# A change to a kernel

A Trainium2 kernel in raw Bass. Each change is traced through the code before it is run; then its result is given, and at the end why.

## The inputs

From the reference program:

~~~python
D_MODEL = 2048
BATCH = 1
SEQ = 256
DEPTH = 2
DEC_BATCH = 1
DEC_SEQ = 64
PAST_LEN = 256
CHUNK = 64
N_A = (DEPTH + 1) // 2
N_C = DEPTH // 2
EPS = 1e-6
RET_HEADS = 8
RET_DK = 128
RET_DV = 128
RET_WIDTH = RET_HEADS * RET_DV
POOL_WINDOWS = (2, 4, 8, 16)
POOL_GROUPS = 4
POOL_WIDTH = D_MODEL // 2
POOL_GROUP_DIM = POOL_WIDTH // POOL_GROUPS
POOL_BUF = max(POOL_WINDOWS) - 1
IN_A = 2 * RET_HEADS * RET_DK + 2 * RET_WIDTH + POOL_WIDTH
ML_HEADS = 8
ML_DK = 128
ML_DV = 256
ML_QK = ML_HEADS * ML_DK
ML_V = ML_HEADS * ML_DV
ML_CONV = 4
IN_C = 2 * ML_QK + 2 * ML_V + 2 * ML_HEADS
D_FF = 5632
FFN_CONV = 3
kernel_name = 'streaming_retention_pool_mlstm_convffn'
_drawn_inputs = setup_inputs
def setup_inputs(seed: int = 0) -> dict:
    key = jax.random.key(seed)
    ks = iter(jax.random.split(key, 40))
    nrm = lambda shape, scale: scale * jax.random.normal(next(ks), shape, jnp.float32)
    return {
        'x_prompt': nrm((BATCH, SEQ, D_MODEL), 1.0),
        'x_sample': nrm((DEC_BATCH, DEC_SEQ, D_MODEL), 1.0),
        'state_ret': nrm((N_A, DEC_BATCH, RET_HEADS, RET_DK, RET_DV), 0.3),
        'cache_pool': nrm((N_A, DEC_BATCH, POOL_BUF, POOL_WIDTH), 1.0),
        'state_mlstm_C': nrm((N_C, DEC_BATCH, ML_HEADS, ML_DK, ML_DV), 0.3),
        'state_mlstm_n': nrm((N_C, DEC_BATCH, ML_HEADS, ML_DK), 0.3),
        'state_mlstm_m': nrm((N_C, DEC_BATCH, ML_HEADS), 1.0),
        'cache_mlstm_conv': nrm((N_C, DEC_BATCH, ML_CONV - 1, 2 * ML_QK), 1.0),
        'cache_ffn_conv': nrm((DEPTH, DEC_BATCH, FFN_CONV - 1, D_FF), 1.0),
        'norm_mix': 1.0 + nrm((DEPTH, D_MODEL), 0.02),
        'norm_ffn': 1.0 + nrm((DEPTH, D_MODEL), 0.02),
        'norm_final': 1.0 + nrm((D_MODEL,), 0.02),
        'w_in_a': nrm((N_A, D_MODEL, IN_A), D_MODEL ** -0.5),
        'w_pool': nrm((N_A, POOL_GROUPS, POOL_GROUP_DIM, POOL_GROUP_DIM), POOL_GROUP_DIM ** -0.5),
        'pool_scale': 1.0 + nrm((N_A, POOL_WIDTH), 0.1),
        'w_out_a': nrm((N_A, RET_WIDTH + POOL_WIDTH, D_MODEL), (RET_WIDTH + POOL_WIDTH) ** -0.5),
        'w_in_c': nrm((N_C, D_MODEL, IN_C), D_MODEL ** -0.5),
        'conv_c_w': nrm((N_C, ML_CONV, 2 * ML_QK), 0.5),
        'conv_c_b': nrm((N_C, 2 * ML_QK), 0.01),
        'b_i': nrm((N_C, ML_HEADS), 0.1),
        'b_f': jnp.linspace(3.0, 6.0, ML_HEADS, dtype=jnp.float32)[None, :] + nrm((N_C, ML_HEADS), 0.1),
        'ml_norm': 1.0 + nrm((N_C, ML_V), 0.02),
        'w_out_c': nrm((N_C, ML_V, D_MODEL), ML_V ** -0.5),
        'w_up': nrm((DEPTH, D_MODEL, D_FF), D_MODEL ** -0.5),
        'w_gate': nrm((DEPTH, D_MODEL, D_FF), D_MODEL ** -0.5),
        'ffn_conv_w': nrm((DEPTH, FFN_CONV, D_FF), 0.6),
        'ffn_conv_b': nrm((DEPTH, D_FF), 0.01),
        'w_down': nrm((DEPTH, D_FF, D_MODEL), D_FF ** -0.5),
    }
def setup_inputs(seed=0):
    import zlib
    import numpy as np
    out = dict(_drawn_inputs(seed))
    spreads = {}
    factors = {'norm_final': 2.91, 'ml_norm': 7.11, 'ffn_conv_b': 7.157}
    for name, (base, spread) in spreads.items():
        noise = np.random.default_rng([zlib.crc32(name.encode()), seed]).standard_normal(out[name].shape)
        drawn = base * np.exp(spread * noise) if base else spread * noise
        out[name] = __import__('jax').numpy.asarray(drawn.astype(out[name].dtype))
    for name, factor in factors.items():
        out[name] = (out[name] * factor).astype(out[name].dtype)
    return out
~~~

## The kernel

This version passes the check below. Parts that the changes do not touch are left out, as marked.

~~~python
from contextlib import ExitStack, contextmanager
import numpy as np
import concourse.bass as bass
from concourse import mybir
F32 = mybir.dt.float32
F32R = mybir.dt.float32r
ALU = mybir.AluOpType
ACT = mybir.ActivationFunctionType
P = 128
D_MODEL, SEQ, DEC_SEQ, PAST_LEN = 2048, 256, 64, 256
T = SEQ + DEC_SEQ
HEADS, DK = 8, 128
RET_DV, ML_DV = 128, 256
# ... lines 14 to 19 left out
RING = 4
UK, UM = 4, 2
UW = UK * UM * P
WIDE_LO = 512 - T
FIRST = 2 * UM * P
AHEAD = RING - 1
U_HEADS = 0
U_POOL = U_HEADS + HEADS * 8
U_OUTA = U_POOL + POOL_GROUPS * 4
U_FFN0 = U_OUTA + KT // UM * 4
FFN_UNITS = FT // UM * 8 + KT // UM * FT // UK
U_ML = U_FFN0 + FFN_UNITS
U_GATES = U_ML + 4
GATE_UNITS = 2
U_OUTC = U_ML + GATE_UNITS + HEADS * 12
U_FFN1 = U_OUTC + KT // UM * 4
UNITS = U_FFN1 + FFN_UNITS
# ... lines 37 to 49 left out
        self.at, self.width = {}, 0
    def add(self, name, width):
        self.at[name] = (self.width, width)
# ... lines 53 to 67 left out
class Count:
    def __init__(self, sem):
        self.sem, self.base, self.n, self.i, self.per = sem, 0, 0, None, 0
    def inc(self, ins):
        ins.then_inc(self.sem, 1)
        self.n += 1
    def value(self):
        known = self.base + self.n
        return known if self.i is None else self.i * self.per + known
# ... lines 77 to 88 left out
class Unit:
    def __init__(self, first, i=None, per=0):
        assert per % RING == 0
        self.first, self.i, self.per = first, i, per
        self.slot = first % RING
    def plus(self, k):
        return Unit(self.first + k, self.i, self.per)
    def number(self, add=0):
        return self.first + add if self.i is None else self.i * self.per + (self.first + add)
    def turn(self, scale, add):
        known = self.first // RING * scale + add
        return known if self.i is None else self.i * (self.per // RING * scale) + known
    @property
    def exists(self):
        return self.first < UNITS
def trunk_kernel(nc, x_in, weights, w_pool_in, cols_in, consts_in, ret_tables_in, ret_state_in, ml_state_in,
                 y_out, ret_out, pool_out, c_out, m_out, conv_out, ffn_out, m_scratch):
    with ExitStack() as ctx:
        def sb(name, width, dt=F32, parts=P):
            return ctx.enter_context(nc.sbuf_tensor(name, [parts, width], dt))
        def sem(name):
            return ctx.enter_context(nc.semaphore(name))
# ... lines 111 to 113 left out
        w_hi, w_lo = sb("w_hi", RING * UW, F32R), sb("w_lo", RING * UW, F32R)
# ... lines 115 to 117 left out
        sq_sum, sq_one = sb("sq_sum", T), sb("sq_one", T)
# ... lines 119 to 137 left out
        first_sq = work[:, heads_only + 6 * T:heads_only + 6 * T + 16 * T]
# ... lines 139 to 155 left out
        QE = 3 + SEQ + 3 + DEC_SEQ
        QW = QE - 3
        TP = 3 * P
        QP = SEQ + 3 + P
        VW = ML_DV + 1
        qk_ext = piece(2 * QE, restart=True)
        qk_pad, qk_tanh = piece(2 * QP), piece(2 * QW)
        qk = qk_pad.rearrange("p (m t) -> p m t", m=2)[:, :, 0:QW]
        conv_rows = piece(16 * 2 * 3)
        g_rows, g_pair, g_tok = piece(TP), piece(TP), piece(TP)
# ... lines 166 to 171 left out
        iw_b, q_iw = piece(DEC_SEQ), piece(P)
        kw_tok = piece(TP)
        vm_pad, vm_tok = piece(2 * TP), piece(3 * VW)
# ... lines 175 to 189 left out
        def first_part(k):
            return slice(k * FIRST, (k + 1) * FIRST)
# ... lines 192 to 202 left out
        mk_blocks = blocks_kv[:, 0:TP].rearrange("p (n s a) -> p n s a", n=3, s=4)
        mv_blocks = blocks_kv.rearrange("p (e n s a) -> p e n s a", e=2, n=3, s=4)
        h_blocks = num_sq.rearrange("p (n e f a) -> p e n f a", n=3, e=2, f=4)
        k_rows = kw_tok.rearrange("p (n c) -> p n c", n=3)
        v_rows = vm_tok.rearrange("p (n c) -> p n c", n=3)[:, :, 0:ML_DV].rearrange("p n (e c) -> p e n c", e=2)
# ... lines 208 to 212 left out
        def two(ap, width=T):
            return ap.rearrange("p (m t) -> p m t", m=2)
# ... lines 215 to 218 left out
        def high(ap, t):
            return ap[:, bass.ds(t * 2 * T, T)]
        def low(ap, t):
            return ap[:, bass.ds(t * 2 * T + T, T)]
        def highs(ap, t):
            return two(ap[:, bass.ds(t * 2 * T, 4 * T)], 2 * T)[:, :, 0:T]
        def lows(ap, t):
            return two(ap[:, bass.ds(t * 2 * T, 4 * T)], 2 * T)[:, :, T:2 * T]
# ... lines 227 to 233 left out
        gb = ctx.enter_context(nc.psum_tensor("gb", [P, 4, 512], F32))
        ab = ctx.enter_context(nc.psum_tensor("ab", [P, 4, 512], F32))
        rt_halves = ab[:, 3, 0:HALF], ab[:, 2, 0:HALF]
        def bank(b, m):
            return gb[:, 2 * b + m, 0:T]
        def banks(b):
            return gb[:, 2 * b:2 * b + 2, 0:T]
        def lows_of(b):
            return gb[:, 2 * b:2 * b + 2, T:T + WIDE_LO]
        left_bank = ab[:, 1, :].rearrange("p (u c) -> p u c", u=2)
        def both(ap):
            return ap.unsqueeze(1).to_broadcast([P, 2, T])
        def sems(text):
            return [sem(name) for name in text.split()]
# ... lines 248 to 253 stand in the diff
            "mix_loaded cols_loaded con_loaded w_pool_loaded ret_table_loaded ret_s0_loaded c_loaded")
        ret_stored, c_stored, y_stored, rows_stored = sems("ret_stored c_stored y_stored rows_stored")
        hi_ready, lo_ready, unit_used, pair_taken = sems("hi_ready lo_ready unit_used pair_taken")
        a_hi_ready, a_ready, sq_done, pool_step = sems("a_hi_ready a_ready sq_done pool_step")
        norm_sum, norm_std, rt_ready = sems("norm_sum norm_std rt_ready")
        first_squares, first_sum, last_added, last_squares, z_ready, rt_half = sems(
            "first_squares first_sum last_added last_squares z_ready rt_half")
        dve_step, = sems("dve_step")
        qk_raw, qk_ready, ret_intra, v_tok_ready, ret_state, mix_ready = sems(
            "qk_raw qk_ready ret_intra v_tok_ready ret_state mix_ready")
        ret_scores, ret_summed, ret_sq_sum = sems("ret_scores ret_summed ret_sq_sum")
        v_turned, v_tok_act, k_turned, k_tok_ready, k_tok_act, gate_ready = sems(
            "v_turned v_tok_act k_turned k_tok_ready k_tok_act gate_ready")
        gate_tanh, ret_sq, ret_std, mix_hi = sems("gate_tanh ret_sq ret_std mix_hi")
        b_ready, = sems("b_ready")
        pooled_ready, pool_summed, pool_hi = sems("pooled_ready pool_summed pool_hi")
        conv_ready, up_ready, f_ready, gelu_ready, up_hi = sems("conv_ready up_ready f_ready gelu_ready up_hi")
        gates_dve, gates_act, gates_turned, gates_tok = sems(
            "gates_dve gates_act gates_turned gates_tok")
        rows_in_dram, m_loaded = sems("rows_in_dram m_loaded")
        qk_conv, qk_tanh_ready, qk_silu, late_ready, iw_ready, dw_ready, ml_intra, vm_tok_ready = sems(
            "qk_conv qk_tanh_ready qk_silu late_ready iw_ready dw_ready ml_intra vm_tok_ready")
        mk_turned, mk_tok_ready, mk_tok_act, vm_tok_act, h_placed, h_placed_act = sems(
            "mk_turned mk_tok_ready mk_tok_act vm_tok_act h_placed h_placed_act")
        ml_scores, vm_turned, ml_summed, num_sq_ready, ml_state, ml_var, ml_std, ml_rs = sems(
            "ml_scores vm_turned ml_summed num_sq_ready ml_state ml_var ml_std ml_rs")
        h_ready, h_turned, o_tanh_ready, ml_y, ml_y_hi, ml_b_ready = sems(
            "h_ready h_turned o_tanh_ready ml_y ml_y_hi ml_b_ready")
        y_ready, y_ready_pool, rt_copied, last_half = sems(
            "y_ready y_ready_pool rt_copied last_half")
        gate_scaled, left_summed, left_turned, left_placed, left_added, squares_before = sems(
            "gate_scaled left_summed left_turned left_placed left_added squares_before")
        def ffn_blocks(unit0, pair0):
            out, f = [], 0
            for k in BLOCKS:
                down_unit, down_pair = unit0 + 4 * k, pair0 + k
                out.append((f, k, unit0, pair0, down_unit, down_pair))
                unit0, pair0, f = down_unit + KT // UM * (k // UK), down_pair + KT // UM, f + k
# ... lines 292 to 294 left out
        def _(sp):
            def load(u):
                if u.i is not None or u.first >= RING:
                    sp.wait_ge(lo_ready, u.number(1 - RING))
                sp.dma_start(raw[:, u.slot * UW:(u.slot + 1) * UW],
                             weights[bass.ds(u.number(), 1)].rearrange("o p n -> p (o n)"))\
                    .then_inc(raw_loaded[u.slot], 16)
# ... lines 302 to 310 left out
            def load_first(k):
                sp.dma_start(raw[:, first_part(k)], weights[k // 2][:, (k % 2) * FIRST:(k % 2 + 1) * FIRST])\
# ... lines 313 to 356 left out
            def load_m(h):
                sp.dma_start(m_b, m_scratch[bass.ds(h, 1)].to_broadcast([P, TP])).then_inc(m_loaded, 16)
            def ml_load(h, j, i=None):
                load(Unit(U_ML + GATE_UNITS + 12 + j) if i is None else Unit(U_ML + GATE_UNITS + 24 + j, i, 12))
                if j == 2 and i is None:
                    sp.wait_ge(gates_dve, 3)
                    sp.wait_ge(gates_act, 4)
                    sp.dma_start(m_scratch, g_rows[0:HEADS, :]).then_inc(rows_in_dram, 16)
# ... lines 365 to 403 left out
        def _(pool):
            step = Count(pool_step)
            def add_square(t, sem_, at):
                pool.wait_ge(pool_step, step.value())
                pool.wait_ge(sem_, at)
                pool.wait_ge(cols_loaded, 16)
                step.inc(nc.gpsimd.tensor_tensor(sq_one[:], tile(x, t), tile(x, t), ALU.mult))
                pool.wait_ge(pool_step, step.value())
                step.inc(nc.gpsimd.tensor_tensor(sq_sum[:], sq_sum[:], sq_one[:], ALU.add))
            def squares(norm, pair, pairs=KT // 2):
                if norm > 1:
                    pool.wait_ge(norm_sum, norm)
                step.inc(nc.gpsimd.memset(sq_sum[:], 0.0))
                with counted(pool, pairs, [(step, 4)]) as i:
                    for m in range(2):
# ... lines 419 to 426 stand in the diff
            pool.wait_ge(rt_half, 1)
            for first, last in ((0, 4), (4, 10)):
                y = y_piece(z, 0, first, last).rearrange("p (k t) -> p k t", k=last - first)
                nc.gpsimd.tensor_tensor(y, y, rt[:, 0:HALF].unsqueeze(1).to_broadcast([P, last - first, HALF]),
                                        ALU.mult).then_inc(y_ready_pool, 1)
        @block.tensor
        def _(pe):
            def unit(u, kg, groups, act, b, taken=None, outs=UM):
                pe.wait_ge(lo_ready, u.number(1))
                if kg == 0 and taken is not None:
                    pe.wait_ge(pair_taken, taken)
                for m in range(outs):
                    for k in range(UK):
                        at = u.slot * UW + (k * outs + m) * P
                        hi, lo = high(act, kg * UK + k), low(act, kg * UK + k)
                        for n, (w, v) in enumerate(((w_hi, hi), (w_hi, lo), (w_lo, hi))):
                            last = nc.tensor.matmul(bank(b, m), w[:, at:at + P], v,
                                                    start=kg == k == n == 0,
                                                    stop=kg == groups - 1 and k == UK - 1 and n == 2)
                last.then_inc(unit_used, 1)
            def left_of(u, q, quads, act, out):
                for k in range(UK):
                    t = (q * UK + k) * 2 * T + T + WIDE_LO
                    w = w_hi[:, u.slot * UW:(u.slot + 2) * UW].rearrange("p (u k c) -> p u k c", u=2, k=UK)
                    last = nc.tensor.matmul(out, act[:, t:t + P], w[:, :, k, :], start=q == k == 0,
                                            stop=q == quads - 1 and k == UK - 1)
                return last
            def wide_quad(u, q, quads, act, taken, group, apart=0, fresh=None, out=left_bank):
                final, low_first = q == quads - 1, q % 2 == 1
                if q == 0:
                    if fresh is not None:
                        pe.wait_ge(fresh[0], fresh[1] + fresh[2])
                    pe.wait_ge(hi_ready, u.number(2))
                    pe.wait_ge(left_turned, group)
                    left_of(u, 0, quads, act, out)
                def next_left():
# ... lines 463 to 466 left out
                    pe.wait_ge(hi_ready, u.number(4))
# ... lines 468 to 470 left out
                def high_weights(p, ms=range(UM)):
                    if q == 0:
                        pe.wait_ge(pair_taken, taken + p)
                    for m in ms:
                        for k in range(UK):
                            at, t = u.plus(p).slot * UW + (k * UM + m) * P, (q * UK + k) * 2 * T
                            last = nc.tensor.matmul(gb[:, 2 * p + m, :], w_hi[:, at:at + P], act[:, t:t + 512],
                                                    start=q == k == 0, stop=final and low_first and k == UK - 1)
                    if low_first:
                        last.then_inc(unit_used, 1)
                def low_weights(p, ms=range(UM)):
                    pe.wait_ge(lo_ready, u.number(p + 1))
                    for m in ms:
                        for k in range(UK):
# ... lines 485 to 487 left out
                    if not low_first:
                        last.then_inc(unit_used if UM - 1 in ms else last_half, 1)
# ... lines 490 to 510 left out
            def first_norm():
                pe.wait_ge(con_loaded, 16)
                pe.wait_ge(first_sum, 1)
                small(ab[:, 0, 0:T], ones, first_sq[:, 0:T]).then_inc(norm_sum, 1)
            def norm(k):
                pe.wait_ge(sq_done, k)
                small(ab[:, 0, 0:T], ones, sq_sum[:]).then_inc(norm_sum, 1)
# ... lines 518 to 556 left out
            def head(h, i):
                for j in range(8):
                    q, kg = divmod(j, 4)
                    unit(Unit(16 + j, i, 8), kg, 4, a, q, i * 2 + (q + 3))
# ... lines 561 to 567 left out
            def first_units():
                for k in range(UK):
                    hi, lo, at = high(a, k), low(a, k), first_part(k).start
# ... lines 571 to 573 left out
                    else:
                        pe.wait_ge(a_ready, k // 2 + 1)
                        pe.wait_ge(hi_ready, k // 2 + 1)
                    for m in range(2 * UM):
                        for n, v in enumerate((hi, lo)):
                            nc.tensor.matmul(gb[:, m, 0:T], w_hi[:, at + m * P:at + (m + 1) * P], v,
                                             start=k == n == 0, stop=False)
                    if k % 2 == 0:
                        pe.wait_ge(first_w, k // 2 + 1)
                    else:
                        pe.wait_ge(lo_ready, k // 2 + 1)
                    for m in range(2 * UM):
                        last = nc.tensor.matmul(gb[:, m, 0:T], w_lo[:, at + m * P:at + (m + 1) * P], hi,
# ... lines 587 to 598 stand in the diff
                if j == 0:
                    first_norm()
                if j == 2:
                    ret_scores_of(0)
                if j == 4:
                    ret_sums(0)
# ... lines 605 to 611 left out
            for p in range(POOL_GROUPS):
                for kg in range(4):
                    j = 4 * p + kg
                    unit(Unit(U_POOL + j), kg, 4, a, p % 2, PR_POOL + p - 1)
# ... lines 616 to 628 left out
            def ffn(unit0, pair0, k_norm, a_base, f_base, group, last=False):
                for n, (f, k, u0, p0, down_u, down_p) in enumerate(ffn_blocks(unit0, pair0)):
                    done = 0
                    if n == 0:
                        for q in range(4):
                            wide_quad(Unit(u0 + 2 * q), q, 4, a, p0 - 1, group, fresh=(a_ready, a_base, 2))
# ... lines 635 to 642 left out
                    quads = k // UK
# ... lines 644 to 657 left out
            def gate_unit(g):
                u = Unit(U_GATES + g)
                pe.wait_ge(lo_ready, u.number(1))
# ... lines 661 to 666 left out
                last.then_inc(unit_used, 1)
# ... lines 668 to 672 left out
            def ml_scores_of(h):
# ... lines 674 to 678 left out
                small(ab[:, 2, TP:4 * P], k[:, s:s + P], q[:, s:s + P]).then_inc(ml_scores, 1)
            def ml_sums(h):
# ... lines 681 to 694 left out
                small(ab[:, 1, VW:2 * VW - P], k2, v2[:, P:VW]).then_inc(ml_summed, 1)
            for j in range(4):
                pe.wait_ge(a_ready, 16 + 2 * j + 2)
# ... lines 698 to 702 left out
            for j in range(8):
                q, kg = divmod(j, 4)
# ... lines 705 to 709 left out
            def ml_head(h, j, u, b):
                q, kg = divmod(j, 4)
# ... lines 712 to 740 left out
        def _(act):
            def split(u):
                if not u.exists:
                    return
                act.wait_ge(raw_loaded[u.slot], u.turn(16, 16))
                if u.i is not None or u.first >= RING:
                    act.wait_ge(unit_used, u.number(1 - RING))
                at = u.slot * UW
                nc.scalar.activation(w_hi[:, at:at + UW], raw[:, at:at + UW], ACT.Copy).then_inc(hi_ready, 1)
# ... lines 750 to 783 left out
            def ret_mix(h):
                act.wait_ge(mix_ready, h + 1)
                act.wait_ge(cols_loaded, 16)
                nc.scalar.activation(high(b, h), mix, ACT.Copy).then_inc(mix_hi, 1)
# ... lines 788 to 803 left out
            def first_upper(k):
# ... lines 805 to 809 left out
                nc.scalar.activation(w_hi[:, at], raw[:, at], ACT.Copy).then_inc(hi_ready if k % 2 else first_w_hi, 1)
# ... lines 811 to 813 left out
            for q in range(4):
# ... lines 815 to 822 left out
                nc.scalar.activation(first_sq[:, q * 4 * T:(q + 1) * 4 * T], x[:, q * 4 * T:(q + 1) * 4 * T],
                                     ACT.Square).then_inc(first_squares, 1)
# ... lines 825 to 885 left out
            def ffn_upper(g, t):
                act.wait_ge(up_ready, g + 1)
                act.wait_ge(cols_loaded, 16)
                nc.scalar.activation(highs(b, t), two(up), ACT.Copy).then_inc(up_hi, 1)
# ... lines 890 to 895 left out
            def ffn(unit0, pair0, k_norm, g0, weight, next_weight, group):
# ... lines 897 to 949 left out
                else:
                    act.wait_ge(pair_taken, down_p + KT // UM - 1)
                    z_of(KT // UM - 2)
            ffn(U_FFN0, PR_FFN0, 1, 0, "ffn0", "mix1", OUT_GROUPS)
            H8 = slice(0, HEADS)
            def gates(j):
                if j == 0:
                    act.wait_ge(gates_dve, 1)
                    nc.scalar.activation(g_u[H8, :], g_e[H8, :], ACT.Exp, scale=-1.0).then_inc(gates_act, 1)
                if j == 1:
                    act.wait_ge(gates_dve, 2)
                    nc.scalar.activation(g_l[H8, :], g_b[H8, :], ACT.Ln).then_inc(gates_act, 1)
                if j == 2:
                    act.wait_ge(gates_dve, 3)
                    nc.scalar.activation(g_pair[64:64 + HEADS, 0:T], g_e[H8, :], ACT.Exp, scale=-1.0)
                    nc.scalar.activation(g_rows[H8, T:T + 1], cols[H8, COL["m0"]:COL["m0"] + 1], ACT.Exp,
                                         bias=g_m[H8, 3:4]).then_inc(gates_act, 1)
                    nc.scalar.activation(g_pair[32:32 + HEADS, 0:SEQ], g_pair[H8, 0:SEQ], ACT.Exp,
                                         bias=g_m[H8, 2:3])
                    nc.scalar.activation(g_pair[32:32 + HEADS, SEQ:T], g_pair[H8, SEQ:T], ACT.Exp,
                                         bias=g_m[H8, 3:4]).then_inc(gates_act, 1)
            def qk_tanh_of(h):
                act.wait_ge(qk_conv, h + 1)
                nc.scalar.activation(two(qk_tanh, QW), qk, ACT.Tanh, scale=0.5).then_inc(qk_tanh_ready, 1)
# ... lines 974 to 999 left out
            def ml_squares(h):
                act.wait_ge(ml_summed, h + 1)
                nc.scalar.activation(blocks(num_sq, ML_DV), ab[:, 0:3, 0:ML_DV], ACT.Square).then_inc(num_sq_ready, 1)
# ... lines 1003 to 1096 left out
        def _(dve):
            step = Count(dve_step)
            V = nc.vector
            def own():
                dve.wait_ge(dve_step, step.value())
            def split(u):
                if not u.exists:
                    return
                dve.wait_ge(hi_ready, u.number(1))
                at = u.slot * UW
                if u.i is None and U_GATES <= u.first < U_GATES + GATE_UNITS:
                    r, w = (v[:, at:at + UW].rearrange("p (k c) -> p k c", k=2 * UK)[:, :, P // 2:P] for v in (raw, w_hi))
                    V.tensor_tensor(w, r, w.bitcast(F32), ALU.subtract).then_inc(lo_ready, 1)
                    return
                V.tensor_tensor(w_lo[:, at:at + UW], raw[:, at:at + UW], w_hi[:, at:at + UW].bitcast(F32),
                                ALU.subtract).then_inc(lo_ready, 1)
            def a_lower(p, weight, ready):
# ... lines 1114 to 1118 left out
                last.then_inc(a_ready, 1)
# ... lines 1120 to 1123 left out
            def used(u_last):
                dve.wait_ge(unit_used, u_last)
# ... lines 1126 to 1141 left out
            def add_wide_to_x(p, b, units, taken):
# ... lines 1143 to 1146 left out
                V.tensor_tensor(two(tiles(x, p * 2))[:, :, 0:WIDE_LO], lows_of(b),
                                two(tiles(x, p * 2))[:, :, 0:WIDE_LO], ALU.add).then_inc(pair_taken, 1)
# ... lines 1149 to 1227 left out
            def pool_steps(j, units, then=None):
                used(units)
                if j:
                    dve.wait_ge(pool_summed, j)
                taken, b = PR_POOL + j + 1, j % 2
                j = POOL_GROUPS - 1 - j
                ext, dst, other = two(pool_ext, EXT), two(pool_a, EXT), two(pool_b, EXT)
                s0 = POOL_BUF + SEQ + POOL_BUF
                src = banks(b)
                V.tensor_copy(ext[:, :, POOL_BUF + SEQ:s0],
                              cols[:, COL["pool_hist"] + 2 * j * POOL_BUF:COL["pool_hist"] + 2 * (j + 1) * POOL_BUF]
                              .rearrange("p (m t) -> p m t", m=2))
                V.tensor_tensor(ext[:, :, POOL_BUF:POOL_BUF + SEQ], src[:, :, 0:SEQ], both(rt[:])[:, :, 0:SEQ],
                                ALU.mult)
                V.tensor_tensor(ext[:, :, s0:EXT], src[:, :, SEQ:T], both(rt[:])[:, :, SEQ:T], ALU.mult)\
                    .then_inc(pair_taken, 1)
                dve.wait_ge(pair_taken, taken)
                if then:
                    then()
                rows = pool_rows[:, 4 * j * POOL_BUF:4 * (j + 1) * POOL_BUF]\
                    .rearrange("p (m g t) -> p m g t", m=2, g=2)
                V.tensor_copy(rows[:, :, 0, :], ext[:, :, SEQ:SEQ + POOL_BUF])
                V.tensor_copy(rows[:, :, 1, :], ext[:, :, EXT - POOL_BUF:EXT])
                src, width = ext, EXT
                for level in range(j + 1):
                    shift = 1 << level
                    width -= shift
                    step.inc(V.tensor_tensor(dst[:, :, 0:width], src[:, :, shift:shift + width],
                                             src[:, :, 0:width], ALU.add))
                    own()
                    src, dst, other = dst, other, dst
                w = 2 << j
                p0, d0 = POOL_BUF - w + 1, s0 - w + 1
                fix = con[:, CON["pool_fix"] + 16 * j:CON["pool_fix"] + 16 * (j + 1)]
                step.inc(V.tensor_tensor(src[:, :, p0:p0 + 16], src[:, :, p0:p0 + 16],
                                         fix.unsqueeze(1).to_broadcast([P, 2, 16]), ALU.mult))
                own()
                V.scalar_tensor_tensor(two(pooled)[:, :, 0:SEQ], src[:, :, p0:p0 + SEQ], 1.0 / w,
                                       ext[:, :, POOL_BUF:POOL_BUF + SEQ], ALU.mult, ALU.subtract)
                V.scalar_tensor_tensor(two(pooled)[:, :, SEQ:T], src[:, :, d0:d0 + DEC_SEQ], 1.0 / w,
                                       ext[:, :, s0:EXT], ALU.mult, ALU.subtract).then_inc(pooled_ready, 1)
            def pool_lower(j):
                dve.wait_ge(pool_hi, j + 1)
                for m in range(2):
                    t = HEADS + 2 * j + m
                    V.scalar_tensor_tensor(low(b, t), ab[:, 2 + m, 0:T], col("pool_scale", 0, 2 * (POOL_GROUPS - 1 - j) + m),
                                           high(b, t).bitcast(F32), ALU.mult, ALU.subtract).then_inc(b_ready, 1)
            def first_lower(k):
# ... lines 1276 to 1279 left out
                V.scalar_tensor_tensor(low(a, k), tile(x, k), col("mix0", k), high(a, k).bitcast(F32),
                                       ALU.mult, ALU.subtract).then_inc(a_ready if k % 2 else first_a, 1)
                if k % 2:
                    dve.wait_ge(hi_ready, k // 2 + 1)
# ... lines 1284 to 1286 left out
                V.tensor_tensor(w_lo[:, at], raw[:, at], w_hi[:, at].bitcast(F32), ALU.subtract)\
                    .then_inc(lo_ready if k % 2 else first_w, 1)
# ... lines 1289 to 1291 left out
            for q in range(4):
                if q == 0:
                    for k in range(UK):
                        first_lower(k)
                else:
                    a_lower(2 * q, "mix0", 2 * q + 1)
                    split(Unit(2 * q))
# ... lines 1299 to 1315 stand in the diff
                if j == 0:
                    norm(0)
                    V.memset(two(pool_ext, EXT)[:, :, 0:POOL_BUF], 0.0)
                    V.memset(k_tok, 0.0)
                    V.memset(v_tok, 0.0)
                    first_qk_scaled()
                    V.tensor_tensor(cos_r, con[:, CON["cos"]:CON["cos"] + T], rt[:], ALU.mult)
                    step.inc(V.tensor_tensor(sin_r, con[:, CON["sin"]:CON["sin"] + T], rt[:], ALU.mult))
# ... lines 1324 to 1334 left out
                if j == 5:
                    own()
# ... lines 1337 to 1344 left out
            with counted(dve, HEADS - 2, [(step, 3)]) as i:
                for j in range(8):
                    split(Unit(16 + AHEAD + j, i, 8))
                    ret_tail(i + 1, j)
                    if j == 4:
                        ret_qk(i + 2, i * 8 + 20)
                    if j == 5:
                        ret_turn_k(i + 2)
                        ret_place_k(i + 2)
# ... lines 1354 to 1363 stand in the diff
                for j in range(8):
                    if j == 5:
                        turn_left(group, bank)
                        place_rest(group)
                    if j == 7:
# ... lines 1369 to 1392 left out
            def extra_a(j):
                if j == 0:
                    pool_steps(3, U_POOL + 16, lambda: split(Unit(U_OUTA + AHEAD)))
# ... lines 1396 to 1398 left out
            def ffn_gate(layer, t, units):
                own()
                ext = two(g_ext, GE)
# ... lines 1402 to 1407 left out
                V.tensor_tensor(two(low_gate)[:, :, 0:WIDE_LO], lows_of(0), r[:, :, 0:WIDE_LO], ALU.mult)
# ... lines 1409 to 1411 left out
            def ffn_conv(layer, t, g):
                dve.wait_ge(gate_scaled, g + 1)
                ext, conv = two(g_ext, GE), two(g_conv, GW)
                rows = ffn_rows[:, bass.ds(t * 4 + layer * FT * 4, 8)].rearrange("p (m g t) -> p m g t", m=2, g=2)
                for n in range(FFN_CONV):
                    for m in range(2):
# ... lines 1418 to 1421 left out
                        else:
                            if m == 0:
                                own()
                            ins = V.scalar_tensor_tensor(conv[:, m, :], ext[:, m, n:n + GW], w, conv[:, m, :],
# ... lines 1426 to 1431 left out
            def ffn_up(units, group, u):
# ... lines 1433 to 1435 left out
                V.tensor_tensor(two(up), banks(1), r, ALU.mult).then_inc(pair_taken, 1)
# ... lines 1437 to 1444 left out
                lo = two(low_gate)
                V.tensor_tensor(ext[:, :, 2:2 + SEQ], ext[:, :, 2:2 + SEQ], lo[:, :, 0:SEQ], ALU.add)
                V.tensor_tensor(ext[:, :, s0:GE], ext[:, :, s0:GE], lo[:, :, SEQ:T], ALU.add).then_inc(gate_scaled, 1)
# ... lines 1448 to 1455 left out
            def ffn_lower(g, t):
                dve.wait_ge(up_hi, g + 1)
                V.tensor_tensor(lows(b, t), two(up), highs(b, t).bitcast(F32), ALU.subtract).then_inc(f_ready, 1)
# ... lines 1459 to 1553 left out
            H8 = slice(0, HEADS)
            C_S = 0.25 * DK ** -0.5
            ends = slice(SEQ - 1, T, DEC_SEQ)
            def gates(j):
# ... lines 1558 to 1571 left out
                if j == 1:
                    dve.wait_ge(gates_act, 1)
                    V.tensor_scalar(g_b[H8, :], g_u[H8, :], 1.0, None, ALU.add).then_inc(gates_dve, 1)
# ... lines 1575 to 1579 left out
                if j == 2:
# ... lines 1581 to 1601 left out
                    V.tensor_tensor(g_e[H8, :], g_b[H8, :], g_rows[H8, 0:T], ALU.add).then_inc(gates_dve, 1)
                    dve.wait_ge(gates_dve, 3)
                    V.tensor_copy(g_m[H8, 0:2], g_e[H8, ends])
                if j == 3:
                    dve.wait_ge(gates_turned, 1)
                    V.tensor_copy(g_tok, ab[:, 0, 0:TP]).then_inc(gates_tok, 1)
            def ml_qk(h, units, b):
# ... lines 1609 to 1618 left out
                for n in range(ML_CONV):
                    for m in range(2):
# ... lines 1621 to 1624 left out
                        else:
                            if m == 0:
                                own()
                            ins = V.scalar_tensor_tensor(z[:, m, :], ext[:, m, n:n + QW], w, z[:, m, :],
# ... lines 1629 to 1635 left out
            def ml_silu(h):
                dve.wait_ge(qk_conv, h + 1)
                dve.wait_ge(qk_tanh_ready, h + 1)
                V.scalar_tensor_tensor(qk, two(qk_tanh, QW), 1.0, qk, ALU.add, ALU.mult).then_inc(qk_silu, 1)
            def ml_turn_k(h):
# ... lines 1641 to 1643 left out
                V.transpose(blocks_kv[:, SEQ:T], k[:, SEQ + 3:QW]).then_inc(mk_turned, 1)
# ... lines 1645 to 1659 left out
            def ml_weigh(h):
                dve.wait_ge(ml_scores, h + 1)
                dve.wait_ge(mk_tok_ready, h + 1)
                dve.wait_ge(mk_tok_act, h + 1)
                for n in range(3):
                    V.tensor_scalar(kw_tok[:, n * P:(n + 1) * P], kw_tok[:, n * P:(n + 1) * P],
                                    gate_of(n, h, 32), 0.5 * DK ** -0.5, ALU.mult, ALU.mult)
                dve.wait_ge(iw_ready, h + 1)
                V.scalar_tensor_tensor(q_iw[:, 0:DEC_SEQ], qk[:, 0, SEQ + 3:QW], 0.5, iw_b, ALU.mult, ALU.mult)
                dve.wait_ge(dw_ready, h + 1)
                V.scalar_tensor_tensor(sm_t, ab[:, 2, :], C_S, dw, ALU.mult, ALU.mult).then_inc(ml_intra, 1)
            def ml_v(h, units, b, gated):
# ... lines 1672 to 1674 left out
                V.tensor_tensor(two(vm_pad, TP)[:, :, 0:T], banks(b), both(rt[:]), ALU.mult).then_inc(pair_taken, 1)
            def ml_turn_v(h):
                dve.wait_ge(pair_taken, h * 3 + (PR_ML + 2))
                V.transpose(blocks_kv, vm_pad).then_inc(vm_turned, 1)
# ... lines 1679 to 1706 left out
            def ml_var_of(h):
# ... lines 1708 to 1713 left out
                step.inc(V.scalar_tensor_tensor(floor_sq, floor_, EPS, floor_, ALU.mult, ALU.mult))
                step.inc(V.tensor_reduce(m_std, blocks(num_sq, ML_DV), mybir.AxisListType.X, ALU.add))
                own()
                step.inc(V.scalar_tensor_tensor(m_std, m_std, 1.0 / ML_DV, floor_sq, ALU.mult, ALU.add))
                own()
# ... lines 1719 to 1722 left out
            def ml_o(h, units, b):
                used(units)
                V.tensor_tensor(two(o_z), banks(b), both(rt[:]), ALU.mult).then_inc(pair_taken, 1)
            def ml_gate(h):
# ... lines 1727 to 1729 left out
                V.scalar_tensor_tensor(two(o_z), two(o_tanh), 1.0, two(h_t, TP)[:, :, 0:T], ALU.add, ALU.mult)\
                    .then_inc(ml_y, 1)
            def ml_lower(h):
                dve.wait_ge(ml_y, h + 1)
                dve.wait_ge(ml_y_hi, h + 1)
                for m in range(2):
                    last = V.scalar_tensor_tensor(low(b, h * 2 + m), o_z[:, m * T:(m + 1) * T],
                                                  col("ml_norm", h * 2, m), high(b, h * 2 + m).bitcast(F32),
# ... lines 1738 to 1750 left out
            def ml_steps(h, j, first, b):
# ... lines 1752 to 1759 left out
                if j == 7:
                    ml_weigh(h)
# ... lines 1762 to 1766 left out
                if j == 11:
                    ml_states(h, True)
                    ml_var_of(h)
            for j in range(12 + GATE_UNITS):
                if j == 0:
# ... lines 1772 to 1793 stand in the diff
                    ml_turn_k(0)
                if j < 9:
                    gates(j - 6)
                if j == 8:
                    ml_v(0, U_ML + GATE_UNITS + 8, 1, False)
                if j == 9:
                    ml_place_k(0)
                if j == 10:
                    dve.wait_ge(mk_tok_ready, 1)
                    dve.wait_ge(mk_tok_act, 1)
                    ml_turn_v(0)
                if j == 11:
                    ml_place_v(0)
                if j == 12:
# ... lines 1808 to 1817 stand in the diff
                    ml_states(0, False)
                    ml_var_of(0)
                if j == 3:
                    ml_rs_of(0)
                ml_steps(1, j, U_ML + GATE_UNITS + 12, 1)
                if j == 5:
                    ml_turn_h(0)
                if j == 6:
                    ml_place_h(0)
                if j == 7:
# ... lines 1828 to 1842 stand in the diff
                    ml_o(HEADS - 1, U_OUTC, 1)
                    ml_turn_h(HEADS - 1)
                    split(Unit(U_OUTC + AHEAD))
                    ml_place_h(HEADS - 1)
                if j == 1:
                    ml_gate(HEADS - 1)
# ... lines 1849 to 1854 left out
            for m in range(2):
# ... lines 1856 to 1859 left out
                step.inc(V.tensor_tensor(tile(x, KT - 2 + m), bank(1, m), tile(x, KT - 2 + m), ALU.add))
                own()
# ... lines 1862 to 1864 left out
            dve.wait_ge(z_ready, KT // UM)
# ... lines 1866 to 1875 left out
def shape_constants():
# ... lines 1877 to 1882 left out
    def put(name, value, rows=P):
        at, width = CON.at[name]
        con[0:rows, at:at + width] = np.asarray(value).reshape(rows, width)
# ... lines 1886 to 1891 left out
    put("gamma_l", np.tile(np.exp(DEC_SEQ * lg), (P, 1)))
    fix = np.stack([(2 << j) / np.minimum(np.arange(16) + 1, 2 << j) for j in range(POOL_GROUPS)])
    put("pool_fix", np.tile(fix.reshape(1, -1), (P, 1)))
# ... lines 1895 to 1897 left out
    for h in range(HEADS):
        tables[h, :, 0:SEQ] = np.where(t >= s, np.exp(lg[h] * np.maximum(t - s, 0)), 0.0) * DK ** -0.5
        tables[h, :, SEQ:T] = np.exp((np.arange(DEC_SEQ) + 1.0) * lg[h])[None, :]
        ends = np.concatenate([SEQ - 1 - np.arange(SEQ), DEC_SEQ - 1 - np.arange(DEC_SEQ)])
        tables[h, :, T:] = (np.exp(ends * lg[h]) * DK ** -0.5)[None, :]
    return con, tables
def units_of(w):
    k, m = w.shape
    return w.reshape(k // (UK * P), UK, P, m // (UM * P), UM * P).transpose(3, 0, 2, 1, 4).reshape(-1, P, UW)
def kernel(**inputs):
    import concourse.bacc as bacc
    from concourse.bass_utils import run_bass_kernel_spmd
    a = {k: np.asarray(v) for k, v in inputs.items()}
    weights = np.zeros((UNITS, P, UW), np.float32)
    w = a["w_in_a"][0]
# ... lines 1913 to 1919 stand in the diff
    def groups_of(v):
        return units_of(v).reshape(OUT_GROUPS, 2, 4, P, UW).transpose(0, 2, 1, 3, 4).reshape(-1, P, UW)
    weights[U_OUTA:U_FFN0] = groups_of(np.concatenate([w[:HEADS * RET_DV], turned]))
    w = a["w_in_c"][0]
    qk_w = w[:, :2 * HEADS * DK].reshape(D_MODEL, 2, HEADS, DK).transpose(0, 2, 1, 3).reshape(D_MODEL, HEADS, 2 * DK)
    v_w = w[:, 2048:4096].reshape(D_MODEL, HEADS, ML_DV)
    o_w = w[:, 4096:6144].reshape(D_MODEL, HEADS, ML_DV)
    heads_c = units_of(np.stack([qk_w, v_w, o_w], 2).reshape(D_MODEL, -1))
    weights[U_ML:U_GATES] = heads_c[:4]
    weights[U_GATES + GATE_UNITS:U_OUTC] = heads_c[4:]
    g_w = w[:, 6144:].reshape(GATE_UNITS, 2 * UK, P, 2, HEADS).transpose(0, 2, 1, 3, 4)
    gate_units = np.zeros((GATE_UNITS, P, 2 * UK, 4, 32), np.float32)
    gate_units[:, :, :, 0:2, 0:HEADS] = g_w
    gate_units[:, :, :, 2:4, 0:HEADS] = g_w
    weights[U_GATES:U_GATES + GATE_UNITS] = gate_units.reshape(GATE_UNITS, P, UW)
    weights[U_OUTC:U_FFN1] = groups_of(a["w_out_c"][0])
    for layer, at in ((0, U_FFN0), (1, U_FFN1)):
        f = 0
        for k in BLOCKS:
            rows = slice(f * P, (f + k) * P)
            gate, up = (units_of(a[n][layer][:, rows]).reshape(k // 2, 4, P, UW) for n in ("w_gate", "w_up"))
            n = 4 * k
            weights[at:at + n] = np.stack([gate, up], 2).reshape(n, P, UW)
            at += n
            n = KT // UM * (k // UK)
            weights[at:at + n] = units_of(a["w_down"][layer][rows]).reshape(4, 2, k // UK, P, UW)\
                .transpose(0, 2, 1, 3, 4).reshape(n, P, UW)
            at += n
            f += k
    w_pool = a["w_pool"][0].reshape(POOL_GROUPS * 2, P, 2 * P).transpose(1, 0, 2).reshape(P, -1)
    x = np.concatenate([a["x_prompt"][0], a["x_sample"][0]])
    x = x.T.reshape(KT, P, T).transpose(1, 0, 2).reshape(P, -1)
    def features(v):
        v = v.reshape(-1, v.shape[-1])
        return v.T.reshape(-1, P, v.shape[0]).transpose(1, 0, 2)
    def by_head(v):
        return v.reshape(P, 2, HEADS, -1).transpose(0, 2, 1, 3)
    cols = np.zeros((P, COL.width), np.float32)
    def put(name, v, rows=P):
        at, width = COL.at[name]
        cols[0:rows, at:at + width] = v.reshape(rows, width)
# ... lines 1961 to 2007 left out
~~~

## The check

Each version is built for the chip and then run in the instruction-level simulator with its race detector on. The run must end, and the outputs must be finite and agree with the reference within bounds. A version can fail by a data race, a semaphore race, a deadlock, NaN or inf, wrong values, a read of memory that it has not written, or a refusal by the build. The simulator fills memory that was never written with NaN and refuses most reads of bytes that still belong to an earlier tile.

## Change 1, to the kernel above

~~~diff
--- before.py
+++ after.py
@@ -248,6 +248,7 @@
         raw_loaded = [sem(f"raw_loaded{s}") for s in range(RING)]
         x_loaded = [sem(f"x_loaded{n}") for n in range(6)]
         first_raw = [sem(f"first_raw{k}") for k in range(2)]
+        pads_ready, = sems("pads_ready")
         zeros_ready, first_a_hi, first_w_hi, first_a, first_w = sems(
             "zeros_ready first_a_hi first_w_hi first_a first_w")
         mix_loaded, cols_loaded, con_loaded, w_pool_loaded, ret_table_loaded, ret_s0_loaded, c_loaded = sems(
@@ -419,8 +420,38 @@
                         add_square(i * 2 + m, pair_taken, i + (pair + 1))
                 pool.wait_ge(pool_step, step.value())
                 nc.gpsimd.tensor_copy(sq_one[:, 0:1], sq_sum[:, 0:1]).then_inc(sq_done, 1)
+            for n in range(1, 4):
+                pool.wait_ge(first_squares, n + 1)
+                if n > 1:
+                    pool.wait_ge(pool_step, step.value())
+                step.inc(nc.gpsimd.tensor_tensor(first_sq[:, 0:4 * T], first_sq[:, 0:4 * T],
+                                                 first_sq[:, n * 4 * T:(n + 1) * 4 * T], ALU.add))
+            pool.wait_ge(pool_step, step.value())
+            step.inc(nc.gpsimd.tensor_tensor(first_sq[:, 0:2 * T], first_sq[:, 0:2 * T], first_sq[:, 2 * T:4 * T],
+                                             ALU.add))
+            pool.wait_ge(pool_step, step.value())
+            nc.gpsimd.tensor_tensor(first_sq[:, 0:T], first_sq[:, 0:T], first_sq[:, T:2 * T], ALU.add)\
+                .then_inc(first_sum, 1)
             squares(1, PR_OUTA)
             squares(2, PR_ML - KT // 2)
+            pool.wait_ge(pool_step, step.value())
+            step.inc(nc.gpsimd.memset(two(qk_ext, QE)[:, :, 0:3], 0.0))
+            pool.wait_ge(pool_step, step.value())
+            step.inc(nc.gpsimd.memset(qk_pad.rearrange("p (m t) -> p m t", m=2)[:, :, QW:QP], 0.0))
+            pool.wait_ge(pool_step, step.value())
+            step.inc(nc.gpsimd.memset(two(vm_pad, TP)[:, :, T:TP], 0.0))
+            pool.wait_ge(pool_step, step.value())
+            step.inc(nc.gpsimd.memset(q_iw[:, DEC_SEQ:P], 0.0))
+            pool.wait_ge(pool_step, step.value())
+            step.inc(nc.gpsimd.memset(vm_tok.rearrange("p (n t) -> p n t", n=3)[:, :, ML_DV:VW], 1.0))
+            pool.wait_ge(pool_step, step.value())
+            step.inc(nc.gpsimd.memset(kw_tok[:, 2 * P:TP], 0.0))
+            pool.wait_ge(pool_step, step.value())
+            step.inc(nc.gpsimd.memset(vm_tok[:, 2 * VW:2 * VW + ML_DV], 0.0))
+            pool.wait_ge(pool_step, step.value())
+            step.inc(nc.gpsimd.memset(g_pair, 0.0))
+            pool.wait_ge(pool_step, step.value())
+            nc.gpsimd.memset(g_rows[0:HEADS, T:TP], 0.0).then_inc(pads_ready, 1)
             squares(3, PR_OUTC)
             squares(4, PR_END - KT // 2, KT // 2 - 2)
             pool.wait_ge(z_ready, KT // UM)
@@ -587,12 +618,29 @@
                                                 start=False, stop=False)
                     if k % 2 == 1:
                         last.then_inc(unit_used, 1)
+            def early_unit(u):
+                pe.wait_ge(a_ready, u + 1)
+                pe.wait_ge(hi_ready, u + 1)
+                at = Unit(u).slot * UW
+                for k in range(2):
+                    hi, lo = high(a, 2 * u + k), low(a, 2 * u + k)
+                    for m in range(2 * UM):
+                        w = w_hi[:, at + k * FIRST + m * P:at + k * FIRST + (m + 1) * P]
+                        nc.tensor.matmul(gb[:, m, 0:T], w, hi, start=False, stop=False)
+                        nc.tensor.matmul(gb[:, m, 0:T], w, lo, start=False, stop=False)
+                pe.wait_ge(lo_ready, u + 1)
+                for k in range(2):
+                    for m in range(2 * UM):
+                        w = w_lo[:, at + k * FIRST + m * P:at + k * FIRST + (m + 1) * P]
+                        last = nc.tensor.matmul(gb[:, m, 0:T], w, high(a, 2 * u + k), start=False, stop=False)
+                last.then_inc(unit_used, 1)
             warm_up()
             first_units()
-            for kg in range(1, 4):
-                pe.wait_ge(a_ready, 2 * kg + 2)
-                unit(Unit(2 * kg), kg, 4, a, 0)
-                unit(Unit(2 * kg + 1), kg, 4, a, 1)
+            for u in range(2, 6):
+                early_unit(u)
+            pe.wait_ge(a_ready, 8)
+            unit(Unit(6), 3, 4, a, 0)
+            unit(Unit(7), 3, 4, a, 1)
             for j in range(8):
                 q, kg = divmod(j, 4)
                 unit(Unit(8 + j), kg, 4, a, q, q + 1)
@@ -1299,17 +1347,9 @@
                     a_lower(2 * q + 1, "mix0", 2 * q + 2)
                     split(Unit(2 * q + 1))
             split(Unit(8))
-            dve.wait_ge(first_squares, 4)
-            w = 8 * T
-            step.inc(V.tensor_tensor(first_sq[:, 0:w], first_sq[:, 0:w], first_sq[:, w:2 * w], ALU.add))
-            own()
-            split(Unit(9))
             dve.wait_ge(con_loaded, 16)
             first_qk()
-            for w in (4 * T, 2 * T):
-                step.inc(V.tensor_tensor(first_sq[:, 0:w], first_sq[:, 0:w], first_sq[:, w:2 * w], ALU.add))
-                own()
-            V.tensor_tensor(first_sq[:, 0:T], first_sq[:, 0:T], first_sq[:, T:2 * T], ALU.add).then_inc(first_sum, 1)
+            split(Unit(9))
             split(Unit(10))
             for j in range(8):
                 split(Unit(8 + AHEAD + j))
@@ -1354,10 +1394,10 @@
                     if j == 7:
                         ret_weigh(i + 2)
             for j in range(16):
+                if j in (4, 8, 12):
+                    pool_steps(j // 4 - 1, U_POOL + j)
                 split(Unit(U_POOL + AHEAD + j))
                 ret_tail(HEADS - 1, j)
-                if j in (4, 8, 12):
-                    pool_steps(j // 4 - 1, U_POOL + j)
                 if j in (9, 13, 15):
                     pool_lower((9, 13, 15).index(j))
             def out_groups(unit0, pair0, weight, a_base, extra, group, bank=1):
@@ -1772,22 +1812,16 @@
                     add_wide_to_x(KT // UM - 1, 1, U_ML, PR_ML)
                     split(Unit(U_ML + AHEAD - 2))
                     split(Unit(U_ML + AHEAD - 1))
+                if j == 13:
+                    ml_weigh(0)
                 split(Unit(U_ML + AHEAD + j))
                 if j == 0:
                     a_lower(KT // UM - 2, "mix1", 23)
                     a_lower(KT // UM - 1, "mix1", 24)
                 if j == 3:
                     norm(2)
-                    V.memset(two(qk_ext, QE)[:, :, 0:3], 0.0)
-                    V.memset(qk_pad.rearrange("p (m t) -> p m t", m=2)[:, :, QW:QP], 0.0)
-                    V.memset(two(vm_pad, TP)[:, :, T:TP], 0.0)
-                    V.memset(q_iw[:, DEC_SEQ:P], 0.0)
-                    V.memset(vm_tok.rearrange("p (n t) -> p n t", n=3)[:, :, ML_DV:VW], 1.0)
-                    V.memset(kw_tok[:, 2 * P:TP], 0.0)
-                    V.memset(vm_tok[:, 2 * VW:2 * VW + ML_DV], 0.0)
-                    V.memset(g_pair, 0.0)
-                    V.memset(g_rows[H8, T:TP], 0.0)
                 if j == 4:
+                    dve.wait_ge(pads_ready, 1)
                     ml_qk(0, U_ML + 4, 0)
                 if j == 5:
                     ml_silu(0)
@@ -1808,10 +1842,7 @@
                     gates(3)
                     dve.wait_ge(gates_tok, 1)
                     ml_late(0)
-                if j == 13:
-                    ml_weigh(0)
             for j in range(12):
-                split(Unit(U_ML + AHEAD + GATE_UNITS + 12 + j))
                 if j == 0:
                     ml_o(0, U_ML + GATE_UNITS + 12, 0)
                 if j == 2:
@@ -1828,15 +1859,16 @@
                     ml_gate(0)
                 if j == 10:
                     ml_lower(0)
+                split(Unit(U_ML + AHEAD + GATE_UNITS + 12 + j))
             with counted(dve, HEADS // 2 - 1, [(step, 16)]) as i:
                 for d in range(2):
                     first = i * 24 + (U_ML + GATE_UNITS + 24 + 12 * d)
                     for j in range(12):
-                        split(Unit(U_ML + AHEAD + GATE_UNITS + 24 + 12 * d + j, i, 24))
                         if j == 0:
                             ml_o(i * 2 + (1 + d), first, 1 - d)
                         ml_steps(i * 2 + (2 + d), j, first, d)
                         ml_tail(i * 2 + (1 + d), j)
+                        split(Unit(U_ML + AHEAD + GATE_UNITS + 24 + 12 * d + j, i, 24))
             def extra_c(j):
                 if j == 0:
                     ml_rs_of(HEADS - 1)
@@ -1913,7 +1945,9 @@
     parts = w[:, :4 * HEADS * DK].reshape(D_MODEL, 4, HEADS, DK).transpose(0, 2, 1, 3).reshape(D_MODEL, -1)
     weights[U_HEADS:U_POOL] = units_of(parts)
     weights[0:8] = weights[0:8].reshape(2, 4, P, UW).transpose(1, 0, 2, 3).reshape(8, P, UW)
-    weights[0:2] = weights[0:2].reshape(2, P, UK, UM * P).transpose(1, 2, 0, 3).reshape(P, 2, UW).transpose(1, 0, 2)
+    for u in (0, 2, 4):
+        weights[u:u + 2] = weights[u:u + 2].reshape(2, P, UK, UM * P).transpose(1, 2, 0, 3)\
+            .reshape(P, 2, UW).transpose(1, 0, 2)
     weights[U_POOL:U_OUTA] = units_of(w[:, 4 * HEADS * DK:]).reshape(POOL_GROUPS, 4, P, UW)[::-1].reshape(-1, P, UW)
     w = a["w_out_a"][0]
     turned = w[HEADS * RET_DV:].reshape(POOL_GROUPS, -1, D_MODEL)[::-1].reshape(-1, D_MODEL)
~~~

### Trace

**Step 1. The hunks, in order.**
- New semaphore `pads_ready`.
- Pool: the sum of `first_sq` (16T columns to T) moves here, on `pool_step` and `first_sum`. After `squares(2, ...)`, nine memsets of pads in `work` end in `pads_ready`.
- PE: `early_unit` for units 2 to 5 (banks `gb[:, 0..3]`, `unit_used`); units 6 and 7 keep `unit`.
- DVE: the `first_sq` adds go, with `first_squares` and three `own()`. `first_qk()` now precedes `split(Unit(9))`.
- DVE: `pool_steps` at j = 4, 8, 12 goes before the split and `ret_tail`.
- DVE: `ml_weigh(0)` goes before the split at j = 13; nine memsets go; `dve.wait_ge(pads_ready, 1)` at j = 4.
- DVE: the split moves to the end of the trip in two mLSTM loops.
- Host: units 2..5 get the layout of units 0 and 1.

**Step 2. Is the sum on Pool complete and ordered?** n = 1 waits `first_squares` 2, so parts 0 and 1 are written. n = 2 waits 3 and `pool_step` 1; n = 3 waits 4 and `pool_step` 2. The fold to 2T waits 3, the fold to T waits 4 and increments `first_sum`. Columns: 4T+4T+4T+4T, then 2T, then T, which covers all 16 tiles. All operands are SBUF, which Pool can reach. Every dependent pair has a completion wait, stricter than the page on GPSIMD in the Trainium skill asks for cores working on their own partitions. `squares(1)` then works on `sq_sum` and `sq_one`, other tensors, and `Count` carries its total as `base` into later loops.

**Step 3. Did the removed DVE waits protect anything?** `first_squares` 4 used to precede `first_qk`. If `first_qk` wrote into columns of `first_sq`, it would now race. In the earlier order columns 0 to 8T were still live across `first_qk`, so it does not write those; `first_sq` starts at `heads_only + 6 * T`, apparently past the earliest head pieces. The body of `first_qk` is left out, so the upper half cannot be settled. The memsets of `k_tok`, `v_tok` and `pool_ext` come after `norm(0)`, whose chain runs through `norm_sum`, hence `first_norm` and `pe.wait_ge(first_sum, 1)`; Pool's accesses precede them.

**Step 4. Could `first_qk` before `split(Unit(9))` block?** It takes head 0, made by units 0 to 7. Those need `lo_ready` up to 8, and `split(Unit(7))` has already been issued. Nothing in units 0 to 7 needs unit 9.

**Step 5. Weights against `early_unit`.** `weights[u:u+2]` becomes [P, 4 k, 2 q, 256] and is cut into two halves of 1024. Unit 2 holds k tiles 4 and 5, unit 3 holds 6 and 7, unit 4 holds 8 and 9, unit 5 holds 10 and 11. The code reads `a` tiles `2 * u + k`: 4, 5 for u = 2 and 10, 11 for u = 5. The offset `k * FIRST + m * P` uses FIRST = 512 and ends at 1024 = UW. The order of m is q0m0, q0m1, q1m0, q1m1, which is `gb[:, 2 * b + m]`. Units 6 and 7 keep the old layout and close the groups with kg = 3. Only `first_units` starts them, so no later start flag clears a partial sum.

**Step 6. Counts for `early_unit`.** `first_lower` brings `a_ready` to 2, and `a_lower(2)` brings it to 3, which u = 2 awaits; u = 5 awaits 6, after pair 5. `hi_ready` and `lo_ready` are 2 after the first two units and u + 1 after unit u. ACT rewrites slot 0 for unit 4 after `unit_used` 1, and slot 2 for unit 6 after 3, when `early_unit(2)` is finished. Each unit increments once, on its last matmul; TensorE completes matmuls in program order. PE waits for less than before, so no cycle appears.

**Step 7. Pads: can Pool write too early?** The last trip of `squares(2)` waits `pair_taken` at 7 + PR_ML - 8 + 1 = PR_ML. That is DVE's last add to x in ffn 0, after the down matmuls and so after the producers of their inputs. From there to the old place of the memsets DVE has only splits, `a_lower` and `norm(2)`. Those use x, a, weights and the norm, whose storage is apart as far as the printed lines show. The layout of `work` is partly left out.

**Step 8. Pads: can anyone read too early?** Each memset waits for the one before, so `pads_ready` covers all nine. DVE waits before `ml_qk(0)`, ahead of its writes to `qk_ext`. The gate steps start at j = 6; ACT's writes to `g_pair` and `g_rows` follow `gates_dve` 3, hence DVE's wait. PE's reads of `q_iw`, `kw_tok` and `vm_tok` follow DVE semaphores. The ones in `vm_tok` (columns 256 of each 257) and the zeros in its third block do not overlap. `g_rows[0:HEADS, T:TP]` equals the former `H8` slice.

**Step 9. `pool_steps` before the split.** At j = 4 it waits `unit_used` U_POOL + 4. The old `split(Unit(U_POOL + 7))` waited on `hi_ready`, which ACT raises only after that same `unit_used` value, so PE already had to get there without `ret_tail(7, 4)`. At j = 8 it also waits `pool_summed` 1; `lo_ready` then reaches U_POOL + 11, so PE can go through unit U_POOL + 10. The unseen PE sum for group 0 would have to follow unit U_POOL + 11 to block. That place is unprinted, though late for it. Whether pool buffers overlap what `ret_tail(7, 4)` reads is unprinted too.

**Step 10. `ml_weigh(0)` and late splits.** At j = 13 splits through U_ML + 15 exist, past head 0's last unit U_ML + 13, so its scores can be issued. SP can load through U_ML + 18 under `lo_ready` U_ML + 16, and also U_ML + 19, well past the `m_scratch` store at j == 2. In the next loop, trip 0's `ml_o` waits units through U_ML + 13, with U_ML + 16 already split. At trip j PE has units through first + j + 2; `ml_qk`-type waits need about first + j - 1. Trip 11 allows first + 13, beyond the head's own first + 11. In the counted loop unit numbers are unchanged and the last split is U_OUTC + 2, where `split(Unit(U_OUTC + AHEAD))` continues.

**Step 11. Weighing.** No fault is established. The riskiest new access is Pool's clearing of `work` pads while DVE is in the mLSTM prologue; `pair_taken` at PR_ML bounds it from below and `dve.wait_ge(pads_ready, 1)` from above. Residual risk lies in aliasing inside `work` around `first_qk` (a race) and in the unprinted PE placement of sums (a deadlock). The forecast is a pass.

Verdict before the run: it passes the check (chance of passing: 82 in 100).

### Result

The version passed the check.

## Why change 1 passed

A near version failed with a data race:

~~~text
RaceCondition: Single-core race (core 0)
WRITE(sq_sum) without proper synchronization with prior op READ(sq_sum) which is Pool instruction #88, but this WRITE is only synchronized with Pool instructions through #87.
Prior Instruction I-779 :  PL TensorCopy wait:S[pool_step]>=79 out=[dt.float32@sq_one_set:[[320, 128], [1, 1]]] in=[dt.float32@sq_sum_set:[[320, 128], [1, 1]]]  update:S[pads_ready]++1
Current Instruction I-781 :  PL Memset wait:S[norm_sum]>=3 out=[dt.float32@sq_sum_set:[[320, 128], [1, 320]]] mode=Const constant=0  update:S[pool_step]++1
~~~

From that version to this one:

~~~diff
--- before.py
+++ after.py
@@ -452,7 +452,5 @@
             step.inc(nc.gpsimd.memset(g_pair, 0.0))
             pool.wait_ge(pool_step, step.value())
-            step.inc(nc.gpsimd.memset(g_rows[0:HEADS, T:TP], 0.0))
-            pool.wait_ge(pool_step, step.value())
-            nc.gpsimd.tensor_copy(sq_one[:, 0:1], sq_sum[:, 0:1]).then_inc(pads_ready, 1)
+            nc.gpsimd.memset(g_rows[0:HEADS, T:TP], 0.0).then_inc(pads_ready, 1)
             squares(3, PR_OUTC)
             squares(4, PR_END - KT // 2, KT // 2 - 2)
~~~

`squares` opens with `step.inc(nc.gpsimd.memset(sq_sum[:], 0.0))`, and before it only `pool.wait_ge(norm_sum, norm)`. That memset does not wait on `pool_step`. It is therefore safe only if every earlier Pool access to `sq_sum` lies behind `norm_sum` or behind a wait that Pool has already made. The last read in `squares(2)` does: its `tensor_copy` increments `sq_done`, `norm(2)` on PE waits `sq_done` 2 and gives `norm_sum` 3, and `squares(3)` waits for 3.

Nine new Pool instructions now stand between. Eight count on `pool_step`; the last, `nc.gpsimd.memset(g_rows[0:HEADS, T:TP], 0.0)`, counts only on `pads_ready`, for which Pool never waits in the printed code. It does not touch `sq_sum`, and DVE waits for it before `ml_qk(0)`.

The near version ended with `nc.gpsimd.tensor_copy(sq_one[:, 0:1], sq_sum[:, 0:1])`, a read of `sq_sum` that increments only `pads_ready`. The wait of I-781 on `norm_sum` 3 does not cover that copy, and the copy's own wait on `pool_step` covers only what came before it: I-781 is ordered only through #87, and the message names I-779 (#88). Recounted, 4 + 33 + 33 + 9 = 79, the copy's wait; here the last memset waits 78.

The rule that a Pool instruction needs a wait or an explicit drain covering an earlier Pool read of the bytes it overwrites is drawn from the message. The GPSIMD page agrees that consecutive Pool instructions are no barrier between the Q7 cores.

The trace in hindsight. The forecast was right. Step 8 came nearest to the decision: it chains the nine memsets and closes DVE's reads through `pads_ready`. It leaves out the other side, the first memset of `squares(3)`, which has no `pool_step` wait, while the last pad instruction is uncounted there. Step 2 looked at `sq_sum` only for `squares(1)`, so the near version's fault lay outside the trace.

Steps 3, 7, 9 and 10 rested in part on left-out lines: the body of `first_qk`, the layout of `work`, the place of PE's pool sums, and "about first + j - 1". The pass settles the doubts about a race in `work` and a deadlock for the simulator; a chip was not run.

To carry over. When Pool instructions are inserted between two calls of a helper whose first write waits on one semaphore only, check that each inserted access to the helper's buffers is covered by that semaphore or by a wait already made, above all the last one if it increments something else.
